# A change to a kernel

A Trainium2 kernel in Tile. Each change is traced through the code before it is run; then its result is given, and at the end why.

## The inputs

From the reference program:

~~~python
D_MODEL = 1024
BATCH = 1
SEQ = 512
DEPTH = 2
DEC_BATCH = 8
DEC_SEQ = 16
PAST_LEN = 256
CHUNK = 64
N_PREV_CHUNKS = 8
WINDOW = N_PREV_CHUNKS * CHUNK
BAND = (N_PREV_CHUNKS + 1) * CHUNK
N_HEADS = 8
HEAD_DIM = 64
ATTN_W = N_HEADS * HEAD_DIM
CONV_W = 512
CONV_K = 3
REL_CLIP = 128
N_REL = 2 * REL_CLIP + 1
D_FF = 2816
EPS = 1e-6
NEG_INF = -1e30
IN_COLS = 3 * CONV_W + 3 * ATTN_W + 2 * D_MODEL
kernel_name = "hybrid_shortconv_chunkband_macaron_step"
_drawn_inputs = setup_inputs
def setup_inputs(seed: int = 0) -> dict:
    key = jax.random.key(seed)
    ks = jax.random.split(key, 24)
    f32 = jnp.float32
    kv_rows = min(WINDOW, PAST_LEN)
    def nrm(k, shape, scale):
        return jax.random.normal(k, shape, f32) * scale
    def gain(k, shape):
        return 1.0 + 0.02 * jax.random.normal(k, shape, f32)
    return {
        "x_prompt": nrm(ks[0], (BATCH, SEQ, D_MODEL), 1.0),
        "x_sample": nrm(ks[1], (DEC_BATCH, DEC_SEQ, D_MODEL), 1.0),
        "cache_k": nrm(ks[2], (DEPTH, DEC_BATCH, kv_rows, N_HEADS, HEAD_DIM), 1.0),
        "cache_v": nrm(ks[3], (DEPTH, DEC_BATCH, kv_rows, N_HEADS, HEAD_DIM), 1.0),
        "state_conv": nrm(ks[4], (DEPTH, DEC_BATCH, CONV_K - 1, CONV_W), 1.0),
        "norm_ffn1": gain(ks[5], (DEPTH, D_MODEL)),
        "w_ffn1_gu": nrm(ks[6], (DEPTH, D_MODEL, 2 * D_FF), D_MODEL ** -0.5),
        "w_ffn1_down": nrm(ks[7], (DEPTH, D_FF, D_MODEL), D_FF ** -0.5),
        "norm_mix": gain(ks[8], (DEPTH, D_MODEL)),
        "w_in": nrm(ks[9], (DEPTH, D_MODEL, IN_COLS), D_MODEL ** -0.5),
        "b_gate": nrm(ks[10], (DEPTH, 2 * D_MODEL), 0.02),
        "w_conv": nrm(ks[11], (DEPTH, CONV_K, CONV_W), CONV_K ** -0.5),
        "rel_bias": nrm(ks[12], (DEPTH, N_HEADS, N_REL), 0.1),
        "w_conv_out": nrm(ks[13], (DEPTH, CONV_W, D_MODEL), CONV_W ** -0.5),
        "w_attn_out": nrm(ks[14], (DEPTH, ATTN_W, D_MODEL), ATTN_W ** -0.5),
        "w_o": nrm(ks[15], (DEPTH, D_MODEL, D_MODEL), D_MODEL ** -0.5),
        "norm_ffn2": gain(ks[16], (DEPTH, D_MODEL)),
        "w_ffn2_gu": nrm(ks[17], (DEPTH, D_MODEL, 2 * D_FF), D_MODEL ** -0.5),
        "w_ffn2_down": nrm(ks[18], (DEPTH, D_FF, D_MODEL), D_FF ** -0.5),
        "norm_final": gain(ks[19], (D_MODEL,)),
    }
def setup_inputs(seed=0):
    import zlib
    import numpy as np
    out = dict(_drawn_inputs(seed))
    spreads = {}
    factors = {'norm_ffn1': 3.304,
     'b_gate': 29.241,
     'rel_bias': 20.466,
     'norm_ffn2': 5.412,
     'norm_final': 8.049}
    for name, (base, spread) in spreads.items():
        noise = np.random.default_rng([zlib.crc32(name.encode()), seed]).standard_normal(out[name].shape)
        drawn = base * np.exp(spread * noise) if base else spread * noise
        out[name] = __import__('jax').numpy.asarray(drawn.astype(out[name].dtype))
    for name, factor in factors.items():
        out[name] = (out[name] * factor).astype(out[name].dtype)
    return out
~~~

## The kernel

This version passes the check below. Parts that the changes do not touch are left out, as marked.

~~~python
from contextlib import ExitStack
import numpy as np
import concourse.bass as bass
import concourse.tile as tile
from concourse import mybir
from concourse._compat import with_exitstack
from concourse.masks import make_identity
F32 = mybir.dt.float32
F32R = mybir.dt.float32r
AF = mybir.ActivationFunctionType
ALU = mybir.AluOpType
PSUM = bass.MemoryType.PSUM
P = 128
D = 1024
L = 2
SEQ = 512
NB = 8
TS = 16
T = SEQ + NB * TS
HT = T // 2
PAST = 256
H = 8
HD = 64
AW = H * HD
CW = 512
FF = 2816
KT = D // P
FT = FF // P
FH = FT // 2
CT = CW // P
CHUNK = 64
CLIP = 128
CH = 1024
EPS = 1e-6
NEG = -1e30
USEG = 2 + TS
NP = KT // 2
NT = T // P
GP = 4
FFNS = {"a0": ((4, 2, 4, 4, 4, 4), 4), "b0": ((2, 4, 4, 4, 8), 0),
        "a1": ((2, 4, 4, 4, 4, 4), 0), "b1": ((2, 4, 4, 4, 5, 3), 0)}
PARTS = slice(0, 3 * P), slice(3 * P, T)
XT4, XN6, XT7, X21, X22, X11, XT5 = range(7)
UW = 2 + SEQ + NB * USEG
O_G1, O_GM, O_G2, O_GF = 0, L * KT, 2 * L * KT, 3 * L * KT
O_BG = O_GF + KT
O_WC = O_BG + L * 2 * KT
O_ST = O_WC + L * 3 * CT
NSM = O_ST + L * CT * NB * 2
# ... lines 50 to 63 left out
def mixer_order():
    out = [("g", m) for m in range(GP)] + [("co", m) for m in range(GP)]
    for b, name in enumerate(("co", "ao")):
        for m in range(0 if b else GP, KT, 2):
            out += [("gu", b * KT + m), (name, m), (name, m + 1)]
    return out + [("o", m) for m in range(KT)]
def kinds():
    out = []
    def plain(n):
        out.extend([8] * (n // 8) + [n % 8] * (n % 8 > 0))
# ... lines 74 to 91 left out
        for what, _ in mixer_order():
# ... lines 93 to 101 left out
def two(ps):
    return ps[:, :, :HT]
def halves(t):
    return t.rearrange("p (a b) -> p a b", a=2)
@with_exitstack
def trunk(ctx: ExitStack, tc: tile.TileContext, xin, wst, small, pbias, samplebias, kcache, vcache,
          yout, ko, vo, co):
    nc = tc.nc
    PE, DVE, ACT, POOL, SP = nc.tensor, nc.vector, nc.scalar, nc.gpsimd, nc.sync
    cp = ctx.enter_context(tc.tile_pool(name="cp", bufs=1))
    xp = ctx.enter_context(tc.tile_pool(name="xp", bufs=1))
    hp = ctx.enter_context(tc.tile_pool(name="hp", bufs=KT))
    wp = ctx.enter_context(tc.tile_pool(name="wp", bufs=3))
    tp = ctx.enter_context(tc.tile_pool(name="tp", bufs=4))
    sp = ctx.enter_context(tc.tile_pool(name="sp", bufs=2))
    ps2 = ctx.enter_context(tc.tile_pool(name="ps2", bufs=2, space=PSUM))
    ps1 = ctx.enter_context(tc.tile_pool(name="ps1", bufs=4, space=PSUM))
    ORDERED = {mybir.EngineType.PE, mybir.EngineType.DVE, mybir.EngineType.Activation}
    def acc(name):
        return ps2.tile([P, 2, 512], F32, tag="acc", name=name)
    def att(name):
        return ps1.tile([P, 512], F32, tag="att", name=name)
    def tmp(name):
        return tp.tile([P, UW], F32, tag="t", name=name)[:, :T]
    def split(hi, lo, src):
        ACT.copy(hi, src)
        DVE.tensor_tensor(out=lo, in0=src, in1=hi.bitcast(F32), op=ALU.subtract)
# ... lines 129 to 137 left out
    raws, ready = [], []
    sums, pool = {}, [None]
    def load(i):
        while len(raws) <= i:
            n = len(raws)
            raw = wp.tile([P, CH], F32, tag="raw", name=f"raw{n}", bufs=3)
            raws.append(raw)
            SP.dma_start(raw, wst[n])
        return raws[i]
    def add(out, a, b):
        DVE.tensor_tensor(out=out, in0=a, in1=b, op=ALU.add)
# ... lines 149 to 151 left out
    def source(i):
        if i >= len(slabs):
            return None
        if i not in sources:
# ... lines 156 to 161 left out
            else:
                rb = load(n + 1)
                if arg == 1 and kind == "gu":
                    st = sums[n] = pool[0].tile([P, CH], F32, tag="s65", name=f"s65_{n}", bufs=1)
# ... lines 166 to 168 left out
                elif arg == 1:
                    flush()
                    st = sums[n] = att(f"s6_{n}")
                    add(ra[:, h1], ra[:, h1], rb[:, h1])
                    add(st, ra[:, h1], rb[:, h2])
                    add(rb[:, h1], rb[:, h1], rb[:, h2])
                    sources[i] = [(st, h1), (rb, h1)]
                elif arg == 2:
                    if kind == "gu":
                        add(ra[:, h1], ra[:, h1], rb[:, h1])
                    add(ra[:, h2], sums.pop(n)[:, h1], ra[:, h2])
                    sources[i] = [(ra, whole)]
                else:
# ... lines 182 to 184 left out
    def prep(i):
# ... lines 186 to 189 left out
        hi = wp.tile([P, CH], F32R, tag="whi", name=f"whi{i}", bufs=3)
        lo = wp.tile([P, CH], F32R, tag="wlo", name=f"wlo{i}", bufs=3)
# ... lines 192 to 198 left out
    def flush():
        for lo, src, hi in pending:
            DVE.tensor_tensor(out=lo, in0=src, in1=hi.bitcast(F32), op=ALU.subtract)
        pending.clear()
    used = [0]
    def slab(hold=False):
        flush()
        i = used[0]
        used[0] += 1
        while len(ready) < min(i + 2, len(slabs)):
            prep(len(ready))
            flush()
        prep(i + 2)
        if not hold:
            flush()
        return ready[i], slabs[i]
    def ahead():
        source(len(ready))
    def begin():
        prep(used[0] + 2)
    def quiet():
        used[0] += 1
        return ready[used[0] - 1]
    def chunk():
        return slab()[0]
    hold = [False]
    class Tiles:
        def __init__(self):
            self.cur = None
            self.at = self.n = 0
        def take(self):
            if self.at == self.n:
                self.cur, (kind, _, width) = slab(hold[0])
                assert kind == "plain"
                self.at, self.n = 0, width // P
            j = self.at
            self.at += 1
            return tuple(c[:, j * P : (j + 1) * P] for c in self.cur)
    tiles = Tiles()
    def steps(ps, ops, at=()):
        n = len(ops)
        for k, (xh, xl) in enumerate(ops):
            if k in at:
                at[k]()
            wh, wl = tiles.take()
            for j, (w, x) in enumerate(((wh, xh), (wh, xl), (wl, xh))):
                for a in range(2):
                    PE.matmul(ps[:, a, :HT], w, x[:, a * HT : (a + 1) * HT],
                              start=k == 0 and j == 0, stop=k == n - 1 and j == 2)
            if k < n - 1:
                yield
    def product(ps, ops, at=()):
        for _ in steps(ps, ops, at):
            pass
    def block(ps, s, half, ops, ks, start, stop):
        for kp in ks:
            w = [z[:, (half * NP + kp) * P : (half * NP + kp + 1) * P] for z in s]
            xh, xl = ops(kp)
            for j, (a, b) in enumerate(((w[0], xh), (w[0], xl), (w[1], xh))):
                PE.matmul(ps, a, b, start=start and kp == 0 and j == 0,
                          stop=stop and kp == NP - 1 and j == 2, skip_group_check=True)
    sm = cp.tile([P, NSM], F32, name="sm")
    ACT.dma_start(sm, small)
    ident = cp.tile([P, P], F32, name="ident")
    make_identity(nc, ident)
    ones = cp.tile([P, P], F32, name="ones")
    POOL.memset(ones, 1.0)
    epst = cp.tile([P, 1], F32, name="epst")
    POOL.memset(epst, EPS)
    early = cp.tile([P, 1], F32, name="early")
    less = cp.tile([P, L * KT], F32, name="less")
    POOL.tensor_scalar(out=less, in0=sm[:, O_GM : O_GM + L * KT], scalar1=-1.0, scalar2=None, op0=ALU.mult)
    x = [xp.tile([P, T], F32, name=f"x{k}") for k in range(KT)]
    for k in range(KT):
        SP.dma_start(x[k], xin[:, k, :])
        if k == 0:
            raws.append(wp.tile([P, CH], F32, tag="raw", name="raw0", bufs=3))
        if k % 2 == 0:
            c = slice(k * P, (k + 2) * P)
            SP.dma_start(raws[0][:, c], wst[0][:, c])
    def norm(name, goff, ssum):
        out = []
        for k in range(KT):
            g = sm[:, goff + k : goff + k + 1]
            hi = hp.tile([P, T], F32R, tag="hhi", name=f"hhi{name}_{k}")
            lo = hp.tile([P, T], F32R, tag="hlo", name=f"hlo{name}_{k}")
            ACT.activation(hi, x[k], AF.Copy, scale=g)
            DVE.scalar_tensor_tensor(out=lo, in0=x[k], scalar=g, in1=hi.bitcast(F32),
                                     op0=ALU.mult, op1=ALU.subtract)
            out.append((hi, lo))
        for k in range(KT):
            if k == 0:
                ACT.activation(ssum, x[k], AF.Square)
            else:
                sq = tmp(f"sq{name}_{k}")
                ACT.activation(sq, x[k], AF.Square)
                DVE.tensor_tensor(out=ssum, in0=ssum, in1=sq, op=ALU.add)
        st = Stats(name)
        st.caps = sp.tile([P, T], F32, tag="rr", name=f"caps{name}", bufs=2)
        st.rr = sp.tile([P, T], F32, tag="rr", name=f"rr{name}", bufs=2)
        def stats():
            st.sums([ssum], att(f"nps{name}"))
            st.roots()
            st.turn(ssum, st.r)
            for a in range(2):
                c = slice(a * HT, (a + 1) * HT)
                ps = att(f"nbc{name}_{a}")[:, :HT]
                PE.matmul(ps, ones, ssum[:, c], start=True, stop=True)
                ACT.copy(st.rr[:, c], ps)
        return out, st, stats
    class Stats:
        def __init__(self, name):
            self.name = name
            self.s = sp.tile([P, NT], F32, tag="nrms", name=f"nrms{name}", bufs=3)
            self.r = sp.tile([P, NT], F32, tag="ninv", name=f"ninv{name}", bufs=2)
        def sums(self, parts, ps):
            self.ps = ps
            for c in range(NT):
                for i, z in enumerate(parts):
                    PE.matmul(ps[:, c : c + 1], z[:, c * P : (c + 1) * P], ones[:, 0:1],
                              start=i == 0, stop=i == len(parts) - 1)
        def roots(self):
            ACT.activation(self.s, self.ps[:, :NT], AF.Sqrt, bias=epst[:, 0:1], scale=1.0 / D)
            DVE.reciprocal(self.r, self.s)
        def turn(self, out, r):
            n = out.shape[1] // P
            DVE.tensor_tensor(out=out.rearrange("p (c t) -> p c t", c=n),
                              in0=ident.unsqueeze(1).to_broadcast([P, n, P]),
                              in1=r.unsqueeze(2).to_broadcast([P, n, P]), op=ALU.mult)
    def scaled(out, ps, rr):
        DVE.tensor_tensor(out=halves(out), in0=two(ps), in1=halves(rr), op=ALU.mult)
    class Expand(Stats):
        def __init__(self, fp, name, goff, prev):
            super().__init__(name)
            self.fp, self.goff, self.prev = fp, goff, prev
            self.ssum = fp.tile([P, T], F32, tag="ssum", name=f"ssum{name}", bufs=1)
            self.rho = fp.tile([P, T], F32, tag="rho", name=f"rho{name}", bufs=1)
            self.ops, self.late = [], []
            self.sq = self.rest = self.rr = None
            self.known = False
        def final(self, m, square=True):
            kp, odd = divmod(m, 2)
            n = f"{self.name}_{kp}"
            if not odd:
                self.E = self.fp.tile([P, 3, HT], F32, name=f"xe{n}", tag="even", bufs=1)
                hi = self.fp.tile([P, 7, HT], F32R, name=f"xhi{n}", tag=f"xhi{kp}")
                lo = self.fp.tile([P, 7, HT], F32R, name=f"xlo{n}", tag=f"xlo{kp}")
                self.ops.append((hi, lo))
            else:
                O = self.fp.tile([P, 5, HT], F32, name=f"xo{n}", tag="odd", bufs=1)
            E = self.E
            hi, lo = self.ops[kp]
            end = m == KT - 1
            if square:
                self.square(m)
            g = sm[:, self.goff + m : self.goff + m + 1]
            B = O[:, 3:5] if odd else E[:, 0:3:2]
# ... lines 356 to 374 left out
                def rest():
                    ACT.copy(hi[:, 0:3], O[:, 0:3])
                    self.late.append((lo[:, 0:3], O[:, 0:3], hi[:, 0:3]))
                    if end:
                        self.flush()
# ... lines 380 to 386 left out
        def flush(self):
            for lo, src, hi in self.late:
                DVE.tensor_tensor(out=lo, in0=src, in1=hi.bitcast(F32), op=ALU.subtract)
            self.late.clear()
        def weights(self, m):
            if m == KT - 3:
                source(used[0] + 3)
            elif m == KT - 1:
                self.flush()
                ahead()
                flush()
                begin()
        def square(self, m):
            if m == 0:
                ACT.activation(self.ssum, x[0], AF.Square)
            else:
                self.sq = tmp(f"sq{self.name}_{m}")
                ACT.activation(self.sq, x[m], AF.Square)
        def add(self):
            if self.sq is not None:
                add(self.ssum, self.ssum, self.sq)
            self.sq = None
        def total(self, ps):
            self.sums([self.ssum], ps)
        def root(self):
            ACT.activation(self.s, self.ps[:, :NT], AF.Sqrt, bias=epst[:, 0:1], scale=1.0 / D)
        def diagonal(self):
            DVE.reciprocal(self.r, self.s)
            if self.prev is not None:
                DVE.tensor_tensor(out=self.r, in0=self.r, in1=self.prev.s, op=ALU.mult)
            self.turn(self.ssum, self.r)
        def spread(self, ps):
            for a in range(2):
                c = slice(a * HT, (a + 1) * HT)
                PE.matmul(ps[a], ones, self.ssum[:, c], start=True, stop=True)
            for a in range(2):
                ACT.copy(self.rho[:, a * HT : (a + 1) * HT], ps[a])
            ACT.activation(early, epst, AF.Silu)
            self.known = True
        def inverse(self):
            self.rr = sp.tile([P, T], F32, tag="rr", name=f"rr{self.name}", bufs=2)
            DVE.tensor_tensor(out=self.rr, in0=self.rho, in1=self.prev.rr, op=ALU.mult)
    def opening(fp, name, goff, n, put, tails):
# ... lines 430 to 432 left out
        whi, wlo = (wp.tile([P, CH], F32R, tag=f"w{t}", name=f"w{t}0", bufs=3) for t in ("hi", "lo"))
        ready.append((whi, wlo))
        for k in range(KT):
            g = sm[:, goff + k : goff + k + 1]
            hi = hp.tile([P, T], F32R, tag="hhi", name=f"hhi{name}_{k}")
            lo = hp.tile([P, T], F32R, tag="hlo", name=f"hlo{name}_{k}")
# ... lines 439 to 451 left out
        def out(i):
# ... lines 453 to 461 left out
            u = tmp(f"u{name}_{j}") if j > 1 else sp.tile([P, T], F32, tag="rr", name=f"u{name}_{j}", bufs=2)
# ... lines 463 to 468 left out
        def begun():
            ex.total(att(f"nps{name}"))
            ex.root()
            ex.diagonal()
        at = {2: {4: begun}, 3: {1: lambda: ex.spread([att(f"nbc{name}_{a}")[:, :HT] for a in range(2)])}}
        for i in range(2 * n):
            ps.append(acc(f"po{name}_{i}"))
            product(ps[i], h, at.get(i, {}))
            if i > 1:
# ... lines 478 to 503 left out
        def parts(j, u):
            hi = hp.tile([P, T], F32R, tag="hhi", name=f"ahi{name}_{j}")
            lo = hp.tile([P, T], F32R, tag="hlo", name=f"alo{name}_{j}")
            split(hi, lo, u)
            put(j, (hi, lo))
# ... lines 509 to 512 left out
    def gate_up(fp, n, ex, first, turned, tails, put, j):
        pa, pb, pc = (att(f"p{i}{n}")[:, :HT] for i in "abc")
        def cap(name):
            return fp.tile([P, HT], F32, tag="cap", name=f"{name}{n}", bufs=4)
        def mul(ps, s, half, x, ks, start, stop):
            block(ps, s, half, lambda kp: tuple(z[:, x] for z in ex.ops[kp]), ks, start, stop)
# ... lines 519 to 522 left out
        rho = ex.rho
        if first:
            new = not ex.known
            s0, s1 = quiet(), quiet()
# ... lines 527 to 554 left out
            def third():
                mul(pc, s2, 1, X22, every, False, True)
                add(u[:, t2], pc, u2)
            if new:
                third()
                ex.total(acc(f"nps{n}")[:, 0])
                ex.root()
                ex.diagonal()
# ... lines 563 to 566 left out
            if new:
                nbc = acc(f"nbc{n}")
                ex.spread([nbc[:, a, :HT] for a in range(2)])
            DVE.tensor_tensor(out=g[:, t2], in0=g[:, t2], in1=rho[:, t2], op=ALU.mult)
            if not new:
# ... lines 572 to 606 left out
        def tail():
            begin()
            DVE.tensor_tensor(out=g, in0=g, in1=rho, op=ALU.mult)
            DVE.tensor_tensor(out=u, in0=u, in1=g, op=ALU.mult)
            flush()
            hi = hp.tile([P, T], F32R, tag="hhi", name=f"ahi{n}")
            lo = hp.tile([P, T], F32R, tag="hlo", name=f"alo{n}")
            split(hi, lo, u)
            put(j, (hi, lo))
            ahead()
        tails.append(tail)
        if first and turned:
            tails.append(ex.inverse)
    def ffn(name, fp, ex, goff, after, end=False):
# ... lines 621 to 627 left out
        for what, a in ffn_order(name):
# ... lines 629 to 642 left out
                nxt.all([act[j] for j in js])
                break
            for m, js in a:
                pd = acc(f"pd{name}_{js[0]}_{m}")
                product(pd, [act[j] for j in js])
                done = nxt and m == KT - 1
                if nxt:
                    nxt.weights(m)
                DVE.scalar_tensor_tensor(out=halves(x[m]), in0=two(pd), scalar=0.5,
                                         in1=halves(x[m]), op0=ALU.mult, op1=ALU.add)
                if not done:
                    flush()
                if nxt:
                    nxt.final(m)
        hold[0] = False
        if not nxt:
            flush()
        return nxt
    def mixer(l, after):
        with tc.tile_pool(name=f"yp{l}", bufs=1, reuse_waits="tile") as yp:
            yas = yp.tile([P, CT, T], F32, name=f"ya{l}")
            h, st, stats = norm(f"m{l}", O_GM + l * KT, yas[:, 0, :])
            rr = st.rr
            ycs = [yp.tile([P, T], F32, name=f"yc{l}_{c}") for c in range(CT)]
            with tc.tile_pool(name=f"mp{l}", bufs=2, reuse_waits="tile") as mp:
                cn = mp.tile([P, CT, 2 * (1 + NB)], F32, name=f"cn{l}", bufs=1)
                gates = {}
                def gate(m, then=None):
                    for _ in gate_steps(m, then):
                        pass
                def gate_steps(m, then=None):
                    pg = acc(f"pgate{l}_{m}")
                    yield from steps(pg, h)
                    if then:
                        then()
                    gates[m] = tmp(f"g{l}_{m}")
                    scaled(gates[m], pg, rr)
                    sigmoid(gates[m], m)
                def sigmoid(g, m, scale=1.0):
                    bg = O_BG + l * 2 * KT + m
                    ACT.activation(g, g, AF.Sigmoid, bias=sm[:, bg : bg + 1], scale=scale)
                def others():
                    for c in range(CT):
                        yield from conv(l, c, h, rr, cn, ycs[c])
                    POOL.dma_start(co[l], cn)
                    for m in range(2):
                        yield from gate_steps(m)
                        yield
                with tc.manual_schedule(engines={mybir.EngineType.PE}):
                    attention(l, h, st, stats, mp, yas, others())
            with tc.tile_pool(name=f"gp{l}", bufs=1, reuse_waits="tile") as gp, \
                 tc.manual_schedule(engines=ORDERED):
                hold[0] = True
                mo = outputs(l, gp, h, st, ycs, yas, gate, sigmoid, gates)
        ex = after(st)
        with tc.manual_schedule(engines=ORDERED):
            hold[0] = True
            for m in range(KT):
                po = acc(f"po{l}_{m}")
                product(po, mo)
                ex.weights(m)
                DVE.tensor_tensor(out=halves(x[m]), in0=two(po), in1=halves(x[m]), op=ALU.add)
                if m < KT - 1:
                    flush()
                ex.final(m)
        return ex
    def outputs(l, gp, h, st, ycs, yas, gate, sigmoid, gates):
        rr, t1, t2 = st.rr, slice(0, HT), slice(HT, T)
        spare = [gp.tile([P, 2, T], F32, name=f"mm{l}_{i}") for i in range(2)]
        mm = ycs + [spare[i // 2][:, i % 2] for i in range(CT)]
        ts = [tuple(gp.tile([P, 4, HT], F32R, name=f"t{i}{l}_{kp}") for i in ("hi", "lo"))
              for kp in range(NP)]
        A, B = (0, 1), (2, 3)
        def operands(kp, two):
            z = spare[kp % 2].rearrange("p a (b t) -> p (a b) t", b=2)
            (xe, ge), (xo, go) = ((x[k], O_GM + l * KT + k) for k in (2 * kp, 2 * kp + 1))
            ge, no, go = sm[:, ge : ge + 1], less[:, go - O_GM : go - O_GM + 1], sm[:, go : go + 1]
            if two is A:
                ACT.activation(z[:, 3], xe[:, t2], AF.Copy, scale=ge)
            for o, a, s, b in (((1, xe[:, t1], ge, 3), (0, xo[:, t2], no, 1)) if two is A else
                               ((2, xo[:, t2], go, 3), (3, xo[:, t1], no, 0))):
                DVE.scalar_tensor_tensor(out=z[:, o], in0=a, scalar=s, in1=z[:, b],
                                         op0=ALU.mult, op1=ALU.subtract)
            c = slice(two[0], two[1] + 1)
            ACT.copy(ts[kp][0][:, c], z[:, c])
        def rest(kp, two):
            z = spare[kp % 2].rearrange("p a (b t) -> p (a b) t", b=2)
            c = slice(two[0], two[1] + 1)
            DVE.tensor_tensor(out=ts[kp][1][:, c], in0=z[:, c], in1=ts[kp][0][:, c].bitcast(F32),
                              op=ALU.subtract)
        def halves_of_h(odd, c):
            return lambda kp: tuple(z[:, c] for z in h[2 * kp + odd])
        def made(i):
            return lambda kp: tuple(z[:, i] for z in ts[kp])
        X11, X21, X22 = halves_of_h(0, t1), halves_of_h(1, t1), halves_of_h(1, t2)
# ... lines 738 to 740 left out
        def gate_pair(m, then=None):
            n = f"{l}_{m}"
            pa, pb, pc = (att(f"q{i}{n}")[:, :HT] for i in "abc")
            u, g = gates[m], gates[m + 1] = tmp(f"g{n}"), tmp(f"g{n}_1")
            c5 = gp.tile([P, HT], F32, tag="cap", name=f"c5_{n}")
# ... lines 746 to 775 left out
        def parts(pool, tag, name, src):
            hi, lo = (pool.tile([P, T], F32R, tag=f"{tag}{i}", name=f"{name}{i}") for i in ("hi", "lo"))
            split(hi, lo, src)
            return hi, lo
        def out(m, y, then=None):
            py = acc(f"py{l}_{m}")
            product(py, y)
            if then:
                then()
            g = gates[m]
            if m < KT:
                DVE.tensor_tensor(out=halves(mm[m]), in0=two(py), in1=halves(g), op=ALU.mult)
            else:
                DVE.tensor_tensor(out=halves(g), in0=two(py), in1=halves(g), op=ALU.mult)
                add(mm[m - KT], mm[m - KT], g)
            flush()
        yc, ya, mo = [], [], []
        def take(y, name, srcs):
            for c, src in enumerate(srcs):
                y.append(parts(gp, f"y{c}", f"{name}{l}_{c}", src))
        def give(ms):
            for m in ms:
                mo.append(parts(hp, "h", f"m{l}_{m}", mm[m]))
        gate(2, lambda: (flush(), take(yc, "yc", ycs), operands(0, A), operands(0, B)))
        flush()
        gate(3, lambda: (rest(0, A), rest(0, B), operands(1, A), operands(1, B)))
        rest(1, A)
        rest(1, B)
        operands(2, A)
        flush()
        out(0, yc)
        rest(2, A)
        operands(3, A)
        out(1, yc)
        rest(3, A)
        operands(2, B)
        out(2, yc)
        rest(2, B)
        operands(3, B)
        out(3, yc)
        rest(3, B)
        for m in range(GP, 2 * KT, 2):
            gate_pair(m, (lambda: take(ya, "ya", [yas[:, c, :] for c in range(CT)])) if m == KT else None)
            y = yc if m < KT else ya
            last = m == 2 * KT - 2
            out(m, y, (lambda: give(range(3))) if last else None)
            out(m + 1, y, (lambda: give(range(3, 6))) if last else None)
        give(range(6, KT))
        return mo
    def attention(l, h, norms, stats, mp, yas, others):
        rr = norms.rr
        npair = H // 2
        nt = T // P
        NQ = SEQ // P
        KS = PAST + TS
        bd = mp.tile([P, NB, npair, 2 * TS], F32, name=f"bd{l}", bufs=1)
        POOL.memset(bd, 0.0)
        ks = mp.tile([P, npair, NB * TS], F32, name=f"ks{l}", bufs=1)
        qa, ka = {}, {}
        def qproj(p):
            pq = acc(f"pq{l}_{p}")
            yield from steps(pq, h, {5: stats} if p == 0 else {})
            t = qa[p] = mp.tile([P, T], F32, name=f"q{l}_{p}", tag="q")
            DVE.scalar_tensor_tensor(out=halves(t), in0=two(pq), scalar=HD ** -0.5,
                                     in1=halves(rr), op0=ALU.mult, op1=ALU.mult)
            for e in range(2):
                r = slice(e * HD, (e + 1) * HD)
                POOL.tensor_copy(bd[r, :, p, e * TS : (e + 1) * TS],
                                 t[r, SEQ:].rearrange("p (b t) -> p b t", b=NB))
            yield
        def kproj(p):
            pk = acc(f"pk{l}_{p}")
            yield from steps(pk, h)
            t = ka[p] = mp.tile([P, T], F32, name=f"k{l}_{p}", tag="k")
            scaled(t, pk, rr)
            POOL.dma_start(ko[l, :, p, :], t)
            POOL.tensor_copy(ks[:, p, :], t[:, SEQ:])
            yield
        def work():
            for p in range(1, npair):
                yield from qproj(p)
                yield from kproj(p)
            yield from others
        def fill(n):
            for _ in range(n):
                next(stream, None)
        for _ in qproj(0):
            pass
        for _ in kproj(0):
            pass
        stream = work()
        rc = norms.r
        pv2 = [acc(f"pv{l}_{i}") for i in range(2)]
        pv = [pv2[t // 2][:, t % 2, :] for t in range(4)] + [att(f"pv{l}_4")]
        for c in range(KT // 2):
            wh, wl = chunk()
            for kk in range(2):
                xh, xl = h[2 * c + kk]
                for t in range(nt):
                    for j, (w, xx) in enumerate(((wh, xh), (wh, xl), (wl, xh))):
                        PE.matmul(pv[t], xx[:, t * P : (t + 1) * P],
                                  w[:, kk * AW : (kk + 1) * AW],
                                  start=c == 0 and kk == 0 and j == 0,
                                  stop=c == KT // 2 - 1 and kk == 1 and j == 2)
        vs = []
        for t in range(nt):
            vt = mp.tile([P, AW], F32, name=f"v{l}_{t}", bufs=1)
            ACT.activation(vt, pv[t], AF.Copy, scale=rc[:, t : t + 1])
            POOL.dma_start(vo[l, t], vt)
            vs.append(vt)
        vnew = vs[NQ]
        offs = [sum(P * (i + 1) for i in range(n)) for n in range(NQ)]
        weights = {}
        def scores(p):
            heads = [2 * p + e for e in range(2)]
            bias, ss, st = [], [], []
            for hh in heads:
                n = f"{l}_{hh}"
                bias.append(mp.tile([P, SEQ], F32, name=f"bias{n}", tag="bias"))
                POOL.dma_start(bias[-1], pbias[l, hh])
                POOL.memset(bias[-1][0:CHUNK, SEQ - CHUNK :], NEG)
                ss.append(mp.tile([P, offs[-1] + SEQ], F32, name=f"s{n}", tag="s"))
                st.append(mp.tile([P, 4, NQ], F32, name=f"st{n}", tag="st"))
            for i in (0, NQ - 1, *range(1, NQ - 1)):
                w = (i + 1) * P
                if i == NQ - 1:
                    both = acc(f"pss{l}_{p}")
                    pss = [both[:, e, :w] for e in range(2)]
                else:
                    pss = [att(f"pss{l}_{hh}_{i}")[:, :w] for hh in heads]
                for e in range(2):
                    r = slice(e * HD, (e + 1) * HD)
                    PE.matmul(pss[e], qa[p][r, i * P : (i + 1) * P], ka[p][r, :w], start=True, stop=True)
                for e in range(2):
                    DVE.tensor_tensor_reduce(
                        out=ss[e][:, offs[i] : offs[i] + w], in0=pss[e], in1=bias[e][:, SEQ - w :],
                        scale=1.0, scalar=NEG, op0=ALU.add, op1=ALU.max, accum_out=st[e][:, 0, i : i + 1])
            for e, hh in enumerate(heads):
                weigh(hh, ss[e], st[e])
        def weigh(hh, s, st):
            softmax(s, st, [(offs[i], (i + 1) * P) for i in range(NQ)])
            weights[hh] = s
        def values(p):
            pt = [mp.tile([P, offs[-1] + SEQ], F32, name=f"pt{l}_{2 * p + e}", tag="pt") for e in range(2)]
            at = [sum(P * (NQ - i) for i in range(j)) for j in range(NQ)]
            def turn(j, e):
                w = (NQ - j) * P
                s = weights[2 * p + e]
                ptp = att(f"ptp{l}_{2 * p + e}_{j}")[:, :w]
                for i in range(j, NQ):
                    PE.transpose(ptp[:, (i - j) * P : (i - j + 1) * P],
                                 s[:, offs[i] + j * P : offs[i] + (j + 1) * P], ident)
                (ACT.copy if e else DVE.tensor_copy)(pt[e][:, at[j] : at[j] + w], ptp)
            for j in range(NQ):
                for e in range(2):
                    turn(j, e)
                if j % 2:
                    yield
            py = att(f"py{l}_{p}")
            for j in range(NQ):
                for e in range(2):
# ... lines 937 to 939 left out
            ACT.copy(yas[:, p, 0:SEQ], py)
            yield
        fill(4)
        for p in range(npair):
            scores(p)
            fill(12)
            vals = values(p)
            next(vals)
            fill(2)
            next(vals)
            fill(2)
            next(vals)
        sbias = mp.tile([P, KS], F32, name=f"sbias{l}", bufs=1)
        POOL.dma_start(sbias, samplebias[l])
        G = 4
        held, ptx = {}, [None]
        def sscores(b):
            n = f"{l}_{b}"
            kc = mp.tile([P, npair * KS], F32, name=f"kc{n}", tag="kc")
            kc = kc.rearrange("p (a k) -> p a k", a=npair)
            SP.dma_start(kc[:, :, :PAST], kcache[l, b])
            vraw = mp.tile([P, offs[-1] + SEQ], F32, name=f"vc{n}", tag="s")
            vraw = vraw[:, : 2 * AW].rearrange("p (a k) -> p a k", a=2)
            SP.dma_start(vraw, vcache[l, b])
            rows = slice(b * TS, (b + 1) * TS)
            vn = mp.tile([TS, AW], F32, name=f"vn{n}", tag="vn")
            SP.dma_start(vn, vnew[rows])
            POOL.tensor_copy(kc[:, :, PAST:], ks[:, :, rows])
            pss = att(f"spss{n}")[:, :KS]
            for p in range(npair):
                PE.matmul(pss[32 * p : 32 * p + 32], bd[:, b, p, :], kc[:, p, :],
                          start=True, stop=True)
            s = mp.tile([P, KS], F32, name=f"ss{n}", tag="ss")
            st = mp.tile([P, 4, NQ], F32, name=f"sst{n}", tag="st")
            DVE.tensor_tensor_reduce(out=s, in0=pss, in1=sbias, scale=1.0, scalar=NEG,
                                     op0=ALU.add, op1=ALU.max, accum_out=st[:, 0, 0:1])
            softmax(s, st, [(0, KS)], False)
            held[b] = s, st, vraw, vn
        def svalues(b):
            n = f"{l}_{b}"
            s, st, vraw, vn = held[b]
            ptp = att(f"sptp{n}")
            for j in range(2):
                PE.transpose(ptp[:, j * P : (j + 1) * P], s[:, j * P : (j + 1) * P], ident)
            PE.transpose(ptp[:TS, 2 * P : 3 * P], s[:, PAST:], ident)
            pt = mp.tile([P, 2, P], F32, name=f"spt{n}", tag="spt")
            pn = mp.tile([TS, P], F32, name=f"spn{n}", tag="spn")
            ACT.copy(pt, ptp[:, : 2 * P].rearrange("p (a b) -> p a b", a=2))
            DVE.tensor_copy(pn, ptp[:TS, 2 * P : 3 * P])
            yield
            pys = att(f"spy{n}")[:, :P]
            for j, (w, v) in enumerate(((pn, vn), (pt[:, 0], vraw[:, 0]), (pt[:, 1], vraw[:, 1]))):
                for p in range(npair):
                    r = slice(32 * p, 32 * p + 32)
                    PE.matmul(pys[r], w[:, r], v[:, p * P : (p + 1) * P], start=j == 0, stop=j == 2)
            yx = mp.tile([P, P], F32, name=f"yx{n}", tag="yx")
            ACT.activation(yx, pys, AF.Copy, scale=st[:, 3, 0:1])
            yield
            if b % G == 0:
                ptx[0] = att(f"ptx{n}")
            PE.transpose(ptx[0][:, (b % G) * P : (b % G + 1) * P], yx, ident)
            if b % G == G - 1:
                c0 = SEQ + (b + 1 - G) * TS
                for e in range(2):
                    r = slice(e * HD, (e + 1) * HD)
                    (ACT.copy if e else DVE.tensor_copy)(
                        yas[r, :, c0 : c0 + G * TS].rearrange("p a (b t) -> p a b t", b=G),
                        ptx[0][r].rearrange("p (b a e t) -> p a b e t", b=G, a=npair, e=2)[:, :, :, e, :])
        sscores(0)
        sscores(1)
        for b in range(NB):
            vals = svalues(b)
            fill(7 + b % 2)
            next(vals)
            fill(2)
            next(vals)
            if b + 2 < NB:
                sscores(b + 2)
            fill(2)
            next(vals, None)
        fill(KT * KT)
    def softmax(s, st, parts, whole=True):
        n = len(parts)
        DVE.tensor_scalar(out=st[:, 1, :n], in0=st[:, 0, :n], scalar1=-1.0, scalar2=None, op0=ALU.mult)
        for i, (o, w) in enumerate(parts):
            ACT.activation(s[:, o : o + w], s[:, o : o + w], AF.Exp, bias=st[:, 1, i : i + 1],
                           accum_out=st[:, 2, i : i + 1])
        DVE.reciprocal(st[:, 3, :n], st[:, 2, :n])
        for i, (o, w) in enumerate(parts if whole else ()):
            DVE.tensor_scalar(out=s[:, o : o + w], in0=s[:, o : o + w], scalar1=st[:, 3, i : i + 1],
                              scalar2=None, op0=ALU.mult)
    def conv(l, c, h, rr, cn, y):
        n = f"{l}_{c}"
        pc = acc(f"pc{n}")
        yield from steps(pc, h)
        ct = tmp(f"ct{n}")
        scaled(ct, pc, rr)
        yield
        pv = acc(f"pcv{n}")
        yield from steps(pv, h)
        vt = tmp(f"vt{n}")
        scaled(vt, pv, rr)
        u = tp.tile([P, UW], F32, name=f"u{n}", tag="t")
        us = u[:, 2 + SEQ :].rearrange("p (b t) -> p b t", b=NB)
        POOL.memset(u[:, 0:2], 0.0)
        o = O_ST + (l * CT + c) * NB * 2
        POOL.tensor_copy(us[:, :, 0:2], sm[:, o : o + NB * 2].rearrange("p (b t) -> p b t", b=NB))
        DVE.tensor_tensor(out=u[:, 2 : 2 + SEQ], in0=ct[:, :SEQ], in1=vt[:, :SEQ], op=ALU.mult)
        samp = lambda z: z[:, SEQ:].rearrange("p (b t) -> p b t", b=NB)
        DVE.tensor_tensor(out=us[:, :, 2:], in0=samp(ct), in1=samp(vt), op=ALU.mult)
        POOL.tensor_copy(cn[:, c, 0:2], u[:, SEQ : SEQ + 2])
        POOL.tensor_copy(cn[:, c, 2:].rearrange("p (b t) -> p b t", b=NB), us[:, :, TS:])
        wc = [sm[:, O_WC + (l * 3 + j) * CT + c :][:, 0:1] for j in range(3)]
        ACT.activation(y[:, :SEQ], u[:, 0:SEQ], AF.Copy, scale=wc[0])
        ACT.activation(samp(y), us[:, :, 0:TS], AF.Copy, scale=wc[0])
        for j in (1, 2):
            DVE.scalar_tensor_tensor(out=y[:, :SEQ], in0=u[:, j : j + SEQ], scalar=wc[j],
                                     in1=y[:, :SEQ], op0=ALU.mult, op1=ALU.add)
            DVE.scalar_tensor_tensor(out=samp(y), in0=us[:, :, j : j + TS], scalar=wc[j],
                                     in1=samp(y), op0=ALU.mult, op1=ALU.add)
        yield
        pb = acc(f"pb{n}")
        yield from steps(pb, h)
        bt = tmp(f"bt{n}")
        scaled(bt, pb, rr)
        DVE.tensor_tensor(out=y, in0=y, in1=bt, op=ALU.mult)
        yield
    class Final:
        def __init__(self):
            self.st = Stats("f")
            self.ssum = [pool[0].tile([P, c.stop - c.start], F32, tag=t, name=f"fsum{a}", bufs=1)
                         for a, (c, t) in enumerate(zip(PARTS, ("ssum", "rho")))]
        def all(self, ops):
            ws = [[tiles.take() for _ in ops] for m in range(KT)]
            flush()
            rr = sp.tile([P, PARTS[0].stop], F32, tag="rr", name="frr", bufs=2)
            A, B = PARTS
            for m in range(KT):
                self.product(0, m, ops, ws[m])
                self.take(0, m, m < KT - 1)
            ends = self.ssum[0], self.sq
            for m in range(KT):
                self.product(1, m, ops, ws[m])
                if m == 1:
                    self.ps = att("npsf0")[:, : A.stop // P]
                    for b in range(A.stop // P):
                        for i, z in enumerate(ends):
                            PE.matmul(self.ps[:, b : b + 1], z[:, b * P : (b + 1) * P], ones[:, 0:1],
                                      start=i == 0, stop=i == 1)
                    self.root(0)
                if m == 4:
                    ACT.copy(rr, self.spread(0))
                if m == 5:
                    self.ps = acc("npsf1")[:, :, 0]
                    self.add(self.ssum[1], True)
                if m > 4:
                    self.add(self.sq)
                self.take(1, m, m < 4)
                if m == 2:
                    self.turn(0)
                for k in {5: (0,), 6: (1, 2)}.get(m, ()):
                    self.out(k, A, rr)
            self.add(self.sq, False, True)
            self.root(1)
            for k in range(3, 6):
                self.out(k, A, rr)
            self.turn(1)
            for k in range(6, KT):
                self.out(k, A, rr)
            ps = self.spread(1)
            for k in range(KT):
                self.out(k, B, ps)
        def product(self, a, m, ops, ws):
            n = PARTS[a].stop - PARTS[a].start
            self.pd = att(f"pdf{a}_{m}")[:, :n]
            for k, ((xh, xl), (wh, wl)) in enumerate(zip(ops, ws)):
                for j, (w, z) in enumerate(((wh, xh), (wh, xl), (wl, xh))):
                    PE.matmul(self.pd, w, z[:, PARTS[a]], start=k == 0 and j == 0,
                              stop=k == len(ops) - 1 and j == 2)
        def take(self, a, m, added):
            xm = x[m][:, PARTS[a]]
            DVE.scalar_tensor_tensor(out=xm, in0=self.pd, scalar=0.5, in1=xm, op0=ALU.mult, op1=ALU.add)
            self.sq = self.ssum[a] if m == 0 else tmp(f"sqf{a}_{m}")[:, : xm.shape[1]]
            ACT.activation(self.sq, xm, AF.Square)
            if m and added:
                add(self.ssum[a], self.ssum[a], self.sq)
        def add(self, z, start=False, stop=False):
            for b in range(2):
                PE.matmul(self.ps[:, b : b + 1], z[:, b * P : (b + 1) * P], ones[:, 0:1],
                          start=start, stop=stop)
        def root(self, a):
            cs = slice(PARTS[a].start // P, PARTS[a].stop // P)
            ACT.activation(self.st.s[:, cs], self.ps, AF.Sqrt,
                           bias=epst[:, 0:1], scale=1.0 / D)
        def turn(self, a):
            cs = slice(PARTS[a].start // P, PARTS[a].stop // P)
            DVE.reciprocal(self.st.r[:, cs], self.st.s[:, cs])
            self.st.turn(self.ssum[a], self.st.r[:, cs])
        def spread(self, a):
            ps = att(f"nbcf{a}")[:, : PARTS[a].stop - PARTS[a].start]
            PE.matmul(ps, ones, self.ssum[a], start=True, stop=True)
            return ps
        def out(self, k, c, rr):
            DVE.scalar_tensor_tensor(out=x[k][:, c], in0=x[k][:, c], scalar=sm[:, O_GF + k : O_GF + k + 1],
                                     in1=rr, op0=ALU.mult, op1=ALU.mult)
            (ACT if c == PARTS[1] and k % 2 else SP).dma_start(yout[:, k, c], x[k][:, c])
    fp = ExitStack()
    def open_pool(name):
        pool[0] = fp.enter_context(tc.tile_pool(name=name, bufs=1, reuse_waits="tile"))
# ... lines 1149 to 1155 left out
        def after(st):
            open_pool(f"fp{l}")
            return Expand(pool[0], f"b{l}", O_G2 + l * KT, st)
# ... lines 1159 to 1166 left out
def _cols(w):
    k, m = w.shape
    return w.reshape(k // P, P, m // P, P).transpose(2, 0, 1, 3)
def _stream(i):
    def chunks(tiles):
        if not tiles:
            return np.zeros((0, P, CH), np.float32)
        t = np.concatenate([z.reshape(-1, P, P) for z in tiles])
        t = np.concatenate([t, np.zeros((-len(t) % 8, P, P), t.dtype)])
        return t.reshape(-1, 8, P, P).transpose(0, 2, 1, 3).reshape(-1, P, CH)
    out = []
    for l in range(L):
# ... lines 1179 to 1203 left out
        B, C, V = _cols(B), _cols(C), _cols(V)
# ... lines 1205 to 1221 left out
    def cols(a):
        return a.reshape(-1, P).T
    st = i["state_conv"].reshape(L, NB, 2, CT, P).transpose(4, 0, 3, 1, 2).reshape(P, -1)
# ... lines 1225 to 1235 left out
_OUTS = {
# ... lines 1237 to 1241 left out
def kernel(**inputs):
    import concourse.bacc as _bacc
    from concourse.bass_utils import run_bass_kernel_spmd as _run
    nc = _bacc.Bacc("TRN2", target_bir_lowering=False, num_devices=1)
    arrays, args = {}, []
    for name, a in _layout(inputs).items():
        a = np.ascontiguousarray(a)
        arrays[f"in_{name}"] = a
        args.append(nc.dram_tensor(f"in_{name}", a.shape, mybir.dt.from_np(a.dtype), kind="ExternalInput").ap())
    for name, shape in _OUTS.items():
        args.append(nc.dram_tensor(f"out_{name}", shape, F32, kind="ExternalOutput").ap())
# ... lines 1253 to 1272 left out
~~~

## The check

Each version is built for the chip and then run in the instruction-level simulator with its race detector on. The run must end, and the outputs must be finite and agree with the reference within bounds. A version can fail by a data race, a semaphore race, a deadlock, NaN or inf, wrong values, a read of memory that it has not written, or a refusal by the build. The simulator fills memory that was never written with NaN and refuses most reads of bytes that still belong to an earlier tile. Tile gives a tile its slot at its first write; tiles of one tag take their slots in the order in which the code first writes them, while other ready work may be reordered; a deadlock over slots is found when the kernel is built. The race detector takes semaphore waits and drains, with what follows from them, as order. Queue order serves between TensorE's matmuls and transposes, except in the row-tile case below; on another engine it does not order a compute instruction's write after an earlier compute instruction's read, whatever the distance. It also counts as data races, when nothing orders them, two engines on one PSUM bank and 32-partition quadrant, reads included; two matmuls from different row tiles of one tiling mode into one bank and quadrant; and two Pool instructions in which different Q7 cores both read or both write the same 16 partitions, the cores being counted from each operand's start partition. A wait on an engine's compute instruction covers its earlier compute instructions. Most reads of SBUF or PSUM bytes last written under another tensor's name are refused, padding included.

## Change 1, to the kernel above

~~~diff
--- before.py
+++ after.py
@@ -296,16 +296,17 @@
         st = Stats(name)
         st.caps = sp.tile([P, T], F32, tag="rr", name=f"caps{name}", bufs=2)
         st.rr = sp.tile([P, T], F32, tag="rr", name=f"rr{name}", bufs=2)
-        def stats():
+        def sums():
             st.sums([ssum], att(f"nps{name}"))
             st.roots()
             st.turn(ssum, st.r)
+        def spread():
             for a in range(2):
                 c = slice(a * HT, (a + 1) * HT)
                 ps = att(f"nbc{name}_{a}")[:, :HT]
                 PE.matmul(ps, ones, ssum[:, c], start=True, stop=True)
                 ACT.copy(st.rr[:, c], ps)
-        return out, st, stats
+        return out, st, (sums, spread)
     class Stats:
         def __init__(self, name):
             self.name = name
@@ -834,7 +835,7 @@
         qa, ka = {}, {}
         def qproj(p):
             pq = acc(f"pq{l}_{p}")
-            yield from steps(pq, h, {5: stats} if p == 0 else {})
+            yield from steps(pq, h)
             t = qa[p] = mp.tile([P, T], F32, name=f"q{l}_{p}", tag="q")
             DVE.scalar_tensor_tensor(out=halves(t), in0=two(pq), scalar=HD ** -0.5,
                                      in1=halves(rr), op0=ALU.mult, op1=ALU.mult)
@@ -845,7 +846,7 @@
             yield
         def kproj(p):
             pk = acc(f"pk{l}_{p}")
-            yield from steps(pk, h)
+            yield from steps(pk, h, dict(zip((1, 6), stats)) if p == 0 else {})
             t = ka[p] = mp.tile([P, T], F32, name=f"k{l}_{p}", tag="k")
             scaled(t, pk, rr)
             POOL.dma_start(ko[l, :, p, :], t)
@@ -865,8 +866,7 @@
             pass
         stream = work()
         rc = norms.r
-        pv2 = [acc(f"pv{l}_{i}") for i in range(2)]
-        pv = [pv2[t // 2][:, t % 2, :] for t in range(4)] + [att(f"pv{l}_4")]
+        pv = [att(f"pv{l}_{i}") for i in range(nt - 1)] + [acc(f"pv{l}_{nt - 1}")[:, 0]]
         for c in range(KT // 2):
             wh, wl = chunk()
             for kk in range(2):
@@ -1009,12 +1009,12 @@
         sscores(1)
         for b in range(NB):
             vals = svalues(b)
-            fill(7 + b % 2)
+            fill(6 + b % 2)
             next(vals)
-            fill(2)
-            next(vals)
+            fill(3)
             if b + 2 < NB:
                 sscores(b + 2)
+            next(vals)
             fill(2)
             next(vals, None)
         fill(KT * KT)
~~~

### Trace

1. The hunks, in order.
 - `norm`: `stats` is split into `sums` (column sums into att `nps`, `roots`, `turn` into `ssum`) and `spread` (two `nbc` matmuls, `ACT.copy` into `st.rr`). The return value becomes a pair.
 - `qproj`: the callback `{5: stats}` at p == 0 is removed.
 - `kproj`: it gains `dict(zip((1, 6), stats))` at p == 0.
 - `pv`: tags change from two acc tiles plus one att to four att plus one acc.
 - Sample loop: the `fill` counts change and `sscores(b + 2)` moves before the second `next(vals)`.

2. Callback plumbing. `stats` is `(sums, spread)`, so the dict for p == 0 is `{1: sums, 6: spread}`. `steps` runs over the 8 operands of `h`, and `if k in at: at[k]()` fires at k = 1 and k = 6. Both indices exist, so each callback fires once per layer, inside `kproj(0)`.

3. Who needs what `spread` writes? Before the change `rr` was written at k = 5 of `qproj(0)`, ahead of that projection's evacuation. Readers of `rr = norms.rr` include the `scalar_tensor_tensor` in `qproj`, `scaled(t, pk, rr)` in `kproj`, and the conv and gate code later. Readers of `norms.r` are the `vt` activations and `turn`.

4. Order of the trace. The unchanged lines between the hunks are `for _ in qproj(0): pass`, then `for _ in kproj(0): pass`. The first loop drains the whole generator: 8 steps of matmuls into `pq`, then the tile `qa[0]`, then
`DVE.scalar_tensor_tensor(out=halves(t), in0=two(pq), scalar=HD ** -0.5, in1=halves(rr), ...)`. It also emits the two Pool copies of `t` into `bd`. Only after that does `kproj(0)` begin, and `sums` come at its k = 1.

5. Is there an earlier writer of `st.rr`? `norm` creates it with `sp.tile([P, T], F32, tag="rr", name=f"rr{name}", bufs=2)` and writes nothing there. The norm's ACT and DVE lines write `hi`, `lo`, `ssum` and `sq`. `roots` writes `st.s` and `st.r`, and `turn` writes `ssum`. The only write to `st.rr` in the printed lines is `ACT.copy(st.rr[:, c], ps)` inside `spread`. Between `norm` and `attention`, the printed `mixer` only allocates pools and tiles and defines closures. The `others()` generator is made but not advanced before `stream` is drawn from.

6. Can Tile's reordering put `spread` first? Dependencies come from the traced order. A read traced before the write gives a write-after-read edge, which makes the copies of `spread` wait for the `qproj(0)` read. There is no edge that makes the read wait for the copies, and `manual_schedule` covers PE only and does not swap them either. PE order also places the `nbc` matmuls at k = 6 of `kproj(0)`, after all matmuls of `pq`.

7. What does that read see? The tile named `rrm0` has had no write when it is read, so it has no slot through a first write. Tag "rr" has two slots, used earlier by other names: the `u` tiles of `opening`. Bytes there would be last written under another name, or never written and therefore NaN. Either way this is a read of `rr` before it holds its data. It happens for all 640 columns at l = 0 and again at l = 1 (`rrm1`). Nothing printed fills it first.

8. `kproj(0)` itself: `scaled(t, pk, rr)` follows all 8 steps, hence follows `spread` at k = 6, so this reader has a true edge. `norms.r` is written by `roots` at k = 1, before the `vt` activations. PSUM there is one `nps` and two `nbc` tiles out of four att slots, beside the acc slots for `pq` and `pk`. Nothing wrong in this part.

9. The `pv` hunk. nt = 640/128 = 5, giving `pv0` to `pv3` in att and `pv4` as `acc(...)[:, 0]`, each [128, 512] fp32, one bank. att has exactly 4 slots and acc has 2 slots of two banks, so 4 + 4 = 8 banks in all. The `nps`/`nbc` tiles are read by operations that do not depend on `pv`, so their slots free. Between the allocations and the `vt` activations, the PE stream has only the `chunk()` loop; its `slab` work in `prep` and `source` is partly left out. A printed `s6_{n}` path in `source`, for a kind other than "gu", can take an att slot, but the lines that give the slabs their kinds are left out, so no verdict rests on it. Each accumulation group has its own bank, so `start` flags do not clear a neighbour's bits.

10. The sample loop. `mp` has 2 slots per tag by default. At b = 0, `sscores(2)` is emitted before the second phase of `svalues(0)`, so `vraw`, `vn` and `st` of b = 2 want the slots of b = 0, whose last readers (`pys` matmuls and the `yx` activation) come later in the trace. Is there a cycle? PE issues `spss` for b = 2, needing `kc` (its b = 0 reader is past), `bd` and an att slot, none of which needs `yx`. Then `pys(0)` runs from `pn`, `pt`, `vn(0)`, `vraw(0)`, and `yx` frees `st(0)`. The b = 2 reduce waits for that release, the `vraw` and `vn` DMAs wait for the `pys(0)` matmuls, and no PE instruction ahead of `pys(0)` waits on these. The att tiles alive together are `spss` of b = 2, `spy` of b = 0 and the `ptx` held over four trips, three of four; the `sptp` of b = 0 has already been copied out.

11. A middle trip, b = 4, has the same shape, with `ptx` allocated in the last phase. At b = 6 and 7 no `sscores` is emitted. The final `fill(KT * KT)` exhausts the stream, so the lower `fill` counts lose no work.

12. Weighing. The unwritten `rr` read in `qproj(0)` is certain on every schedule, occurs early in layer 0, and precedes anything the sample loop could do in the simulator. Possible slot pressure in `pv` and the sample loop did not lead to a cycle. A refusal at build is conceivable for a tile read before it is written, but its nature would be the same: a read of memory that holds no data of that tile. The forecast is a failure as a read of never-written or foreign bytes.

Verdict before the run: it reads memory that it has not written, or goes out of bounds (chance of passing: 3 in 100).

### Result

The version read memory that it had not written, or went out of bounds.

~~~text
RuntimeError: Attempt to read data for sbuf tensor rrm0_4491 (id: 532) accessed memory that's potentially conflicting with
  - ua0_0_369 (line 463, id: 63)
~~~

## Trying a fix

Steps 4 to 7 of the trace found this fault: `rrm0_4491` is the unwritten `st.rr` of layer 0, and `ua0_0_369`, which the message places at line 463, is the earlier tile of tag "rr". The repair holds back only the evacuation of `pq` until `spread` has been traced.

~~~diff
--- before.py
+++ after.py
@@ -837,4 +837,6 @@
             pq = acc(f"pq{l}_{p}")
             yield from steps(pq, h)
+            if p == 0:
+                yield
             t = qa[p] = mp.tile([P, T], F32, name=f"q{l}_{p}", tag="q")
             DVE.scalar_tensor_tensor(out=halves(t), in0=two(pq), scalar=HD ** -0.5,
@@ -861,7 +863,12 @@
             for _ in range(n):
                 next(stream, None)
-        for _ in qproj(0):
+        q0, k0 = qproj(0), kproj(0)
+        for _ in range(KT):
+            next(q0)
+        for _ in range(KT - 1):
+            next(k0)
+        for _ in q0:
             pass
-        for _ in kproj(0):
+        for _ in k0:
             pass
         stream = work()
~~~

Eight `next` calls finish the matmuls of `pq`; seven more take `kproj(0)` through k = 6, where `spread` writes `rr`. Both evacuations follow, in their old order. `pq` and `pk` fill the two acc slots, and no third acc tile comes before `pv`. The main remaining risk is hidden: four att slots held by `pv` beside a left-out allocation, or the moved `sscores`. Neither showed a cycle in the printed code. Chance of passing: 84 in 100.

The patched version passed the check.

The run confirms that the split callbacks in `kproj(0)`, the `pv` hunk and the sample loop pass together in the simulator; no run tested a hunk alone, and the patched version was not run on a chip. The patch cures the fault: the read of `rr` now has an earlier write to wait for. It gives up the early evacuation of `pq`, whose acc slot stays held through seven steps of `kproj(0)`.

## Why change 1 failed

The deciding rule is that the check refuses most reads of bytes that still belong to an earlier tile; it comes from the check, and the message applies it. Before the change, `stats` ran at k = 5 of `qproj(0)`, so the copies into `st.rr` were traced ahead of that generator's evacuation and gave it a write to wait for. By the code, a chip would be harmed too, since q would be scaled by leftover data (not run).

The trace in hindsight. The forecast was right. Steps 4 to 7 decided it, and the message settles step 7's doubt between foreign bytes and NaN: they were foreign.

Step 1 says that the return value of `norm` becomes a pair; only its third member does, in `return out, st, (sums, spread)`, as step 2 reads it.

Step 11 is wrong to call the `fill` counts "lower": per trip the fills are 6 + b % 2, 3 and 2, which sum to 11 + b % 2, exactly as before with 7 + b % 2, 2 and 2. Its conclusion that no work is lost holds.

Step 9 left the `s6_{n}` path open on left-out lines; the patched version keeps the `pv` and sample-loop hunks as they were and passed, so no fault showed there in the simulator.

To carry over. When a statistics callback moves from one generator to a later one, list every reader of what it writes, here `rr`, and check that none of them is emitted before the callback; here the earlier generator's evacuation was.
